# A change to a kernel

A Trainium2 kernel in raw Bass. Each change is traced through the code before it is run; then its result is given, and at the end why.

## The inputs

From the reference program:

~~~python
D_MODEL = 1024
BATCH = 1
SEQ = 256
DEPTH = 2
DEC_BATCH = 8
DEC_SEQ = 8
PAST_LEN = 1024
PAGE_SIZE = 128
D_MIX = D_MODEL
D_A = D_MIX // 2
H_A = 4
DV_A = D_A // H_A
DQK_A = DV_A // 2
D_B = D_MIX - D_A
H_B = 4
DK_B = D_B // H_B
DV_B = D_B // H_B
CONV_W = 4
CHUNK = 64
Q_BLOCK = 128
D_FF = 2816
N_EXPERTS = 8
TOP_K = 2
D_FF_E = 2816
ALPHA = (2 * DEPTH) ** 0.25
BETA_INIT = (8 * DEPTH) ** -0.25
LN_EPS = 1e-5
N_DENSE = (DEPTH + 1) // 2
N_MOE = DEPTH // 2
A_Q = 2 * H_A * DQK_A
A_K = 2 * H_A * DQK_A
A_V = H_A * DV_A
B_QKV = 3 * D_B
B_BETA = H_B
B_DECAY = H_B
B_GATE = D_B
D_IN = A_Q + A_K + A_V + B_QKV + B_BETA + B_DECAY + B_GATE
SPLIT_IDX = (A_Q, A_Q + A_K, A_Q + A_K + A_V, A_Q + A_K + A_V + B_QKV,
             A_Q + A_K + A_V + B_QKV + B_BETA, A_Q + A_K + A_V + B_QKV + B_BETA + B_DECAY)
kernel_name = 'hymba_diffattn_gdn_deepnorm_adaln_step'
~~~

The reference program's inputs, by name, type and shape:

~~~text
x_prompt: float32 [1, 256, 1024]
x_sample: float32 [8, 8, 1024]
cache_k: float32 [2, 80, 128, 4, 128]
cache_v: float32 [2, 80, 128, 4, 128]
state_conv: float32 [2, 8, 3, 1536]
state_delta: float32 [2, 8, 4, 128, 128]
page_table: int32 [8, 8]
c_prompt: float32 [1, 1024]
c_sample: float32 [8, 1024]
w_in: float32 [2, 1024, 3592]
w_out: float32 [2, 1024, 1024]
lam_params: float32 [2, 4, 64]
subln_a: float32 [2, 128]
conv_w: float32 [2, 4, 1536]
a_log: float32 [2, 4]
dt_bias: float32 [2, 4]
norm_b: float32 [2, 128]
ada_w: float32 [2, 1024, 6144]
ada_b: float32 [2, 6144]
ln1_g: float32 [2, 1024]
ln1_b: float32 [2, 1024]
ln2_g: float32 [2, 1024]
ln2_b: float32 [2, 1024]
dense_w_up: float32 [1, 1024, 5632]
dense_w_down: float32 [1, 2816, 1024]
moe_router: float32 [1, 1024, 8]
moe_router_b: float32 [1, 8]
moe_w_up: float32 [1, 8, 1024, 5632]
moe_w_down: float32 [1, 8, 2816, 1024]
~~~

## The kernel

This version passes the check below. Parts that the changes do not touch are left out, as marked.

~~~python
from contextlib import ExitStack
import math
import numpy as np
import concourse.bass as bass
from concourse import mybir
ALU = mybir.AluOpType
ACT = mybir.ActivationFunctionType
AX = mybir.AxisListType
F32 = mybir.dt.float32
I32 = mybir.dt.int32
P = 128
D = 1024
KT = D // P
SEQ = 256
# ... lines 15 to 134 left out
def trunk_kernel(nc, x_p, x_s, cache_k, cache_v, st_conv, st_delta, ptab, c_p, c_s, w_in, w_out, lam_p,
# ... lines 136 to 138 left out
    with ExitStack() as ctx:
# ... lines 140 to 143 left out
        ps = ctx.enter_context(nc.psum_tensor("ps", [P, 8, 512], F32))
# ... lines 145 to 175 left out
        onesm = sb("onesm", [P, P])
        mean1 = sb("mean1", [P, P])
# ... lines 178 to 212 left out
        Gb_e, bbs, DT, LT, QK, LM, X, XT, PP, rT, rr, vn, kd, qd, oG, sG = [g4() for _ in range(16)]
        off[0] = 0
        Gb_e1, bbs1, QK1, XT1, qd1, kd1 = [g4() for _ in range(6)]
# ... lines 216 to 226 left out
        Sel, SelG = [cut(3 * XN).rearrange("p (a t) -> p a t", a=3) for _ in range(2)]
# ... lines 228 to 231 left out
        silS, ffr = [piece(512) for _ in range(2)]
# ... lines 233 to 247 left out
        s_adE = sem("mod_rows")
        s_adT = sem("mod_turned")
# ... lines 250 to 442 left out
        def _(sp):
# ... lines 444 to 516 left out
                            for j in (j0, j0 + 1):
                                c, part, q = j // 4, j // 2 % 2, j % 2
                                w0, W = BGROUPS[c]
                                p = turn_of(0, j)
                                slot(p, moe_slot(p, 4, W), ups[0][4 * P * q:4 * P * (q + 1), part * FF + w0:part * FF + w0 + W])
                            for j in (j0, j0 + 1):
                                c, part, q = j // 8, j // 4 % 2, j % 4
                                w0, W = GROUPS[c]
                                p = turn_of(1, j)
                                slot(p, moe_slot(p, 2, W), ups[1][2 * P * q:2 * P * (q + 1), part * FF + w0:part * FF + w0 + W])
                        for d0 in range(0, 12, 2):
                            for x in range(2):
                                for d in (d0, d0 + 1):
                                    f0, nf = (2 * d, 2) if d < 10 else (10 + d, 1)
                                    p = turn_of(x, 24 + d)
                                    slot(p, moe_slot(p, nf, D), dns[x][f0 * P:(f0 + nf) * P, :])
        @block.gpsimd
        def _(pool):
            link = Chain(pool, s_cp)
            nc.gpsimd.memset(onesm[:], 1.0).then_inc(s_ones, 1)
            nc.gpsimd.memset(mean1[:], 1.0 / D).then_inc(s_ones, 1)
            nc.gpsimd.memset(cols[:, 0:1], LN_EPS).then_inc(s_ones, 1)
            nc.gpsimd.memset(cols[:, 1:2], 1e-6).then_inc(s_ones, 1)
            nc.gpsimd.memset(cols[:, 2:3], -0.5 * math.log(P)).then_inc(s_ones, 1)
            nc.gpsimd.memset(cols[:, 3:4], 1.0).then_inc(s_ones, 1)
            nc.gpsimd.memset(small[:], 0.0).then_inc(s_ones, 1)
            nc.gpsimd.memset(siluC[:], 0.0).then_inc(s_ones, 1)
            nc.gpsimd.memset(wba[:, DEPTH * KT:, :], 0.0).then_inc(s_ones, 1)
            nc.gpsimd.memset(wr[:, KT:, :], 0.0).then_inc(s_ones, 1)
            pool.wait_ge(s_pt, 16)
            def store(dst, src):
                pool.dma_start(dst, src).then_inc(s_out, 16)
            for l in range(DEPTH):
                if l > 0:
                    pool.wait_ge(s_mB, 3 * l)
                    pool.wait_ge(s_out, 16 * 8 * l)
                nc.gpsimd.memset(qbd[:], 0.0).then_inc(s_qbz, 1)
                def pages(s):
                    for p in range(NPG):
                        pg = pool.value_load(pt_sb[0:1, bass.ds(s * NPG + p, 1)], min_val=0, max_val=NPOOL - 1)
                        if p >= 4 or not isinstance(s, int) or s > 0 or l > 0:
                            pool.wait_ge(s_kt, 64 * l + s * NPG + p - 3)
                        pool.dma_start(kring[:, p % 4, :], cache_k[l, bass.ds(pg, 1)].rearrange("o k h d -> (o k) (h d)")
                                       ).then_inc(s_kf[p % 4], 16)
                pages(0)
                with pool.Fori(1, NSEQ) as s:
                    pages(s)
                pool.wait_ge(s_va, 2 * (l + 1))
                store(v_p[l, 0].rearrange("(a p) h d -> p a (h d)", p=P), va[:, 0:2, :])
                store(v_s[l].rearrange("s t h d -> (s t) (h d)"), va[0:NS, 2, :])
                pool.wait_ge(s_kst, l + 1)
                store(k_p[l, 0].rearrange("(a p) h d -> p a (h d)", p=P), kst[:, 0:2, :])
                store(k_s[l].rearrange("s t h d -> (s t) (h d)"), kst[0:NS, 2, :])
                pool.wait_ge(s_tailc, l + 1)
                store(cv_p[l, 0], rowb[0:3, :])
                store(cv_s[l].rearrange("s r n -> (s r) n"), rowb[3:27, :])
                pool.wait_ge(s_gor, 3 * l + 2)
                pool.wait_ge(s_mB, 3 * l + 2)
                pool.dma_start(Ss, st_delta[l].rearrange("s h k v -> k s h v")).then_inc(s_S0, 16)
                pool.wait_ge(s_gSc, 34 * l + 2)
                store(dl_p[l, 0].rearrange("h k v -> k h v"), Sp[:])
                pool.wait_ge(s_gSc, 34 * l + 34)
                store(dl_s[l].rearrange("s h k v -> k s h v"), Ss)
            pool.wait_ge(s_y, 3)
            store(y_p[0].rearrange("(a p) n -> p a n", p=P), yrow[:, 0:2, :])
            store(y_s.rearrange("s t n -> (s t) n"), yrow[0:NS, 2, :])
            pool.wait_ge(s_out, 16 * 18)
        @block.tensor
        def _(pe):
            mm, tr = nc.tensor.matmul, nc.tensor.transpose
            def ln(n):
                for k in range(KT):
                    pe.wait_ge(s_lnin, KT * n + k + 1)
                    m = mm(ps[:, 0, 0:NTOK], mean1[:], xT[:, k, :], start=(k == 0), stop=(k == KT - 1))
                m.then_inc(s_mean, 1)
                for k in range(KT):
                    if k % 2 == 0:
                        pe.wait_ge(s_sq, 4 * n + k // 2 + 1)
                    m = mm(ps[:, 1, 0:NTOK], mean1[:], sq[:, k, :], start=(k == 0), stop=(k == KT - 1))
                m.then_inc(s_var, 1)
# ... lines 597 to 602 stand in the diff
                        m = mm(ps[:, b + o, 0:n], w[:, k, o * P:(o + 1) * P], rhs[:, k, 0:n],
                               start=(first and k == 0), stop=(last and k == nk - 1))
                return m
            def narrow(w, b):
                for k in range(KT):
                    g = 32 * (k % 4)
                    m = mm(ps[g:g + 32, b, 0:NTOK], w[:, k:k + 4, :].rearrange("p k n -> p (k n)"), hT[:, k, :],
                           start=(k < 4), stop=(k >= 4))
                m.then_inc(s_nar, 1)
            def narrow_rows(n, b):
                pe.wait_ge(s_narc, n + 1)
                for t, (c0, nt) in enumerate(TILES):
# ... lines 615 to 620 stand in the diff
                for j in range(UP):
                    b = 4 * (j % 2)
                    if j >= 2:
                        pe.wait_ge(s_ff, nff + j - 1)
                    w = take(pos + 2 * j, e)
                    two_tiles(w, b, rhs, n).then_inc(s_chunk, 1)
                    w = take(pos + 2 * j + 1, e)
                    two_tiles(w, b + 2, rhs, n).then_inc(s_chunk, 1)
                pe.wait_ge(s_ff, nff + UP)
            def dense():
                up(POS_MLP[0], 0, 0, hT, NTOK)
                for d in range(4):
                    for i, (f0, nf) in enumerate(DN_ROWS):
                        w = take(POS_MLP[0] + 2 * UP + 3 * d + i)
                        for o in range(2):
                            for k in range(nf):
                                m = mm(ps[:, 2 * d + o, 0:NTOK], w[:, k, o * P:(o + 1) * P], ff[:, f0 + k, :],
                                       start=(i == 0 and k == 0), stop=(i == 2 and k == nf - 1))
                        m.then_inc(s_chunk, 1 + (MLP_POS - MLP_CH if d == 3 and i == 2 else 0))
            def take_moe(p, i, nk, W):
                pe.wait_ge(*moe_full(p, i))
                return moe_slot(p, nk, W)
            def pack(ci, cj, i):
                N = places(ci, cj)[3]
                pe.wait_ge(s_prep, i + 1)
                for k in range(KT):
                    pe.wait_ge(s_fa, KT * i + k + 1)
                    for t in range(3):
                        m = mm(ps[:, k, 0:N], hrow[:, t, k * P:(k + 1) * P], Sel[:, t, 0:N], start=(t == 0), stop=(t == 2))
                    m.then_inc(s_xeT, 1)
            def big_slot(ci, j, i, h):
                halves = BIG[ci][0]
                t0, n = halves[h]
                c, part, q = j // 4, j // 2 % 2, j % 2
                W = BGROUPS[c][1]
                if q == 0:
                    if part == 0:
                        pe.wait_ge(s_bs, 2 + 12 * i + 2 * c + h)
                    else:
                        pe.wait_ge(s_bf, 2 + 12 * i + 2 * c + h)
                w = take_moe(turn_of(0, j), i, 4, W) if h == 0 else moe_slot(turn_of(0, j), 4, W)
                for kk in range(4):
                    k = 4 * q + kk
                    if j < 2 and h == 0:
                        pe.wait_ge(s_xe, KT * i + max(k + 1, 2))
                    for t in range(W // P):
                        m = mm(ps[:, 2 * part + t // 2, 256 * (t % 2):256 * (t % 2) + n], w[:, kk, t * P:(t + 1) * P], XE[:, k, t0:t0 + n],
                               start=(k == 0 and t % 2 == 0), stop=(k == KT - 1 and t % 2 == 1))
                        if len(halves) == 1 and k == 0 and t == 0:
                            m.then_inc(s_bh, 1)
                if len(halves) == 1:
                    m.then_inc(s_chunk, 1)
                elif h == 1:
                    m.then_inc(s_chunk, 1 + 2 * q)
                elif q == 1:
                    m.then_inc(s_bh, 1)
            def small_slot(ci, cj, j, i):
                M, G = SMALL[cj]
                so = places(ci, cj)[2]
                c, part, q = j // 8, j // 4 % 2, j % 4
                W = GROUPS[c][1]
                if q == 0:
                    pe.wait_ge(s_sf, 1 + 3 * i + c)
                w = take_moe(turn_of(1, j), i, 2, W)
                for kk in range(2):
                    k = 2 * q + kk
                    if j == 0 and kk == 0:
                        pe.wait_ge(s_xe, KT * (i + 1))
                    x = XE[:, k, so:so + M]
                    if G == 1:
                        for t in range(W // P):
                            m = mm(ps[:, 4 + 2 * part + t // 4, (t % 4) * P:(t % 4 + 1) * P], w[:, kk, t * P:(t + 1) * P], x,
                                   start=(k == 0 and t % 4 == 0), stop=(k == KT - 1 and (t % 4 == 3 or t == W // P - 1)))
                    elif G == 4 and c == 2:
                        for r in range(2):
                            for g in range(4 - 2 * r):
                                m = mm(ps[M * g:M * (g + 1), 4 + part, P * r:P * (r + 1)], x, w[:, kk, 512 * r + P * g:512 * r + P * (g + 1)],
                                       start=(k == 0 and r == 0), stop=(k == KT - 1 and (r == 1 or g >= 2)))
                    else:
                        n = W // G
# ... lines 701 to 789 left out
                        pe.wait_ge(s_sf, 1 + 3 * (i + 1))
                        turn_small(cj, 2, i)
                    for d in (d0, d0 + 1):
                        down_small(cj, d, i)
                gates(ci, cj, i)
                combine(ci, cj, i)
            pe.wait_ge(s_tab, N_TABLES)
            pe.wait_ge(s_ones, 10)
            for b, n in enumerate((100, 96, 64, 72)):
                m = tr(ps[:, 0, b * P:b * P + n], vrow[0:n, b, :], ident[0:n, 0:n])
            m.then_inc(s_vecT, 1)
            for k in range(KT):
                if k >= 4:
                    pe.wait_ge(s_lnin, k - 3)
                for t, (c0, nt) in enumerate(TILES):
                    m = tr(ps[:, 1 + k % 4, c0:c0 + nt], xrow[0:nt, t, k * P:(k + 1) * P], ident[0:nt, 0:nt])
                m.then_inc(s_xt, 1)
            pe.wait_ge(s_silc, 1)
            def ada_rows(l, q, k, bank):
                pos = ada_pos(l, q, k)
                pe.wait_ge(*full(pos))
                for g in range(4):
                    m = mm(ps[32 * g:32 * g + 32, bank, :], siluC[:, k, :], ring[:, pos % RING, 512 * g:512 * (g + 1)],
                           start=(k == 0), stop=(k == KT - 1))
                m.then_inc(s_chunk, 1)
            def ada_turn(l, q, bank):
                pe.wait_ge(s_adE, 3 * l + q + 1)
                out = ps[:, bank, 0:144].rearrange("p (g t j) -> p g t j", g=4, t=4)
                for t in range(4):
                    m = mm(out[:, :, t, :], mrow[:, t * P:(t + 1) * P],
                           ident.rearrange("p (g j) -> p g j", g=4)[:, :, 0:9], start=True, stop=True)
                m.then_inc(s_adT, 1)
            for k in range(KT):
                ada_rows(0, 0, k, 6)
                if k == 1:
                    ln(0)
            ada_turn(0, 0, 5)
            for l in range(DEPTH):
                if l > 0:
                    ln(4 * l)
                pe.wait_ge(s_hist, 16 * (l + 1))
                for f in range(12):
                    m = tr(ps[:, 7, 24 * f:24 * f + 24], rowb[0:24, f * P:(f + 1) * P], ident[0:24, 0:24])
                m.then_inc(s_histT, 1)
                if l == 0:
                    pe.wait_ge(s_tab2, N_LATE)
                    pe.wait_ge(s_modev, 2)
                h_ready(2 * l)
                for c in range(N_WIN):
                    w = take(POS_WIN[l] + c)
                    if c == 3:
                        pe.wait_ge(s_histc, l + 1)
                    if c >= 4:
                        pe.wait_ge(s_pev, N_WIN * l + c - 3)
                    two_tiles(w, 2 * (c % 4), hT).then_inc(s_chunk, 1)
                pe.wait_ge(s_pev, N_WIN * (l + 1))
                narrow(wba[:, l * KT:, :], 6)
                for c in range(2):
                    w = take(POS_VO[l] + c)
                    for t, (c0, nt) in enumerate(TILES):
                        for k in range(KT):
                            m = mm(ps[0:nt, 3 * c + t, 0:CH], hT[:, k, c0:c0 + nt], w[:, k, :],
                                   start=(k == 0), stop=(k == KT - 1))
                    m.then_inc(s_chunk, 1)
                    if c == 0:
                        narrow_rows(l, 7).then_inc(s_ba, 1)
                pe.wait_ge(s_va, 2 * (l + 1))
                for t, (c0, nt) in enumerate(TILES):
                    for h in range(H):
                        m = tr(ps[0:nt, t, h * P:(h + 1) * P], pA[:, 4 + h, c0:c0 + nt], ident)
                m.then_inc(s_kT, 1)
                pe.wait_ge(s_pev, N_WIN * (l + 1))
                for f in range(12):
                    m = tr(ps[0:27, 3 + f // 4, (f % 4) * P:(f % 4 + 1) * P], tail[:, f, :], ident)
                m.then_inc(s_tailT, 1)
                pe.wait_ge(s_histc, l + 1)
                pe.wait_ge(s_bae, l + 1)
                for b in range(4):
                    pe.wait_ge(s_l2q, 4 * l + b + 1)
                    if b == 1:
# ... lines 870 to 875 stand in the diff
                units = [(h, qt) for h in range(H) for qt in range(2)]
                def scores(u):
# ... lines 878 to 883 stand in the diff
                    if u >= 2:
                        pe.wait_ge(s_pM, 8 * l + u - 1)
                    for m_ in range(2):
                        r = slice(64 * m_, 64 * m_ + 64)
                        m = mm(ps[:, 2 * (u % 2) + m_, 0:nk], pA[r, h, qt * P:(qt + 1) * P],
                               pA[r, 4 + h, 0:nk], start=True, stop=True)
                    m.then_inc(s_pS, 1)
                scores(0)
                for u, (h, qt) in enumerate(units):
                    if u + 1 < 8:
                        scores(u + 1)
                    for k in range(2 * (u % 4), 2 * (u % 4) + 2):
                        ada_rows(l, 1 + u // 4, k, 6 + u // 4)
                    pe.wait_ge(s_pA, 8 * l + u + 1)
                    if u >= 1:
                        pe.wait_ge(s_pTc, 8 * l + u)
                    for kb in range(qt + 1):
                        m = tr(ps[:, 4, kb * P:(kb + 1) * P], scb[:, u % 2, kb * P:(kb + 1) * P], ident)
                    m.then_inc(s_pT, 1)
                    pe.wait_ge(s_pTc, 8 * l + u + 1)
                    if u >= 1:
                        pe.wait_ge(s_pO, 8 * l + u)
                    for kb in range(qt + 1):
                        m = mm(ps[:, 5, 0:P], va[:, kb, h * P:(h + 1) * P], ptr[:, u % 2, kb * P:(kb + 1) * P],
                               start=(kb == 0), stop=(kb == qt))
                    m.then_inc(s_pV, 1)
                    if u % 4 == 0 and u:
                        ada_turn(l, 1, 6)
                ada_turn(l, 2, 7)
                pe.wait_ge(s_pO, 8 * (l + 1))
                def turn_key(i, n):
                    g = NPAIR * l + i
                    pe.wait_ge(s_kf[n % 4], 16 * (4 * g + n // 4 + 1))
                    if not (l == 0 and isinstance(i, int) and i == 0 and n < 2):
                        pe.wait_ge(s_ktA, 16 * g + n - 1)
                    for h in range(H):
                        m = tr(ps[:, n % 2, h * P:(h + 1) * P], kring[:, n % 4, h * P:(h + 1) * P], ident)
                    m.then_inc(s_kt, 1)
                def score_page(i, n):
                    g = NPAIR * l + i
                    a, p = n // NPG, n % NPG
                    if n == 0:
                        turn_key(i, 0)
                    if n + 1 < 2 * NPG:
                        turn_key(i, n + 1)
                    if n == 0:
                        pe.wait_ge(s_qb, g + 1)
                        if not (l == 0 and isinstance(i, int) and i == 0):
                            pe.wait_ge(s_sM, g)
                    pe.wait_ge(s_ktA, 16 * g + n + 1)
                    for h in range(H):
                        m = mm(ps[32 * h:32 * h + 32, 2 + p // 4, (p % 4) * P:(p % 4 + 1) * P], qbd[:, a, h, :],
                               ktb[:, n % 2, h * P:(h + 1) * P], start=(a == 0 and p % 4 == 0), stop=(a == 1 and p % 4 == 3))
                    m.then_inc(s_kmm, 1)
                def score_new():
                    for a in range(2):
                        for h in range(H):
                            m = mm(ps[32 * h:32 * h + 32, 4, 0:NS], qbd[:, a, h, :], pA[:, 4 + h, SEQ:NTOK], start=(a == 0), stop=(a == 1))
                    m.then_inc(s_sS, 1)
                def turn_probs(i):
                    g = NPAIR * l + i
                    pe.wait_ge(s_sP, g + 1)
                    if isinstance(i, int) and i == 0:
                        pe.wait_ge(*mods(l, 1))
                    if not (l == 0 and isinstance(i, int) and i == 0):
                        pe.wait_ge(s_sO, g)
                    for p in range(NPG):
                        tr(ps[:, 5 + p // 4, (p % 4) * P:(p % 4 + 1) * P], scb[:, 0, p * P:(p + 1) * P], ident)
                    tr(ps[0:64, 4, P:2 * P], scb[:, 0, PAST:PAST + NS], ident).then_inc(s_sT, 1)
                def value_page(i, n):
                    g = NPAIR * l + i
                    a, p = n // NPG, n % NPG
                    if n == 0:
                        pe.wait_ge(s_sTc, g + 1)
                        pe.wait_ge(s_sTd, g + 1)
                    out = lambda h: ps[32 * h:32 * h + 32, 7 - 2 * a, 0:P]
                    pe.wait_ge(s_vf[p], 16 * (2 * g + a + 1))
                    for h in range(H):
                        m = mm(out(h), ptb[:, p, 32 * h:32 * h + 32], vring[:, p, h * P:(h + 1) * P], start=(p == 0), stop=False)
                    m.then_inc(s_vd, 1)
                    if p == NPG - 1:
                        for h in range(H):
                            m = mm(out(h), ptb[0:NS, 8, 32 * h:32 * h + 32], va[0:NS, 2, h * P:(h + 1) * P], start=False, stop=True)
                        m.then_inc(s_sV, 1)
                def turn_out(i):
                    g = NPAIR * l + i
                    for a in range(2):
                        pe.wait_ge(s_ob, 2 * g + a + 1)
                        m = mm(ps[:, 6, 32 * a:32 * (a + 1)], ob[:, a, :], C[:, C_PAIR + 32 * a:C_PAIR + 32 * (a + 1)],
                               start=True, stop=True)
                    m.then_inc(s_oT, 1)
                def pair(i):
                    for n in range(LEAD):
                        score_page(i + 1, n)
                    turn_probs(i)
                    for n in range(LEAD, LEAD + 2):
                        score_page(i + 1, n)
                    for n in range(2 * NPG):
                        value_page(i, n)
                        if n + LEAD + 2 < 2 * NPG:
                            score_page(i + 1, n + LEAD + 2)
                            if n + LEAD + 2 == 2 * NPG - 1:
                                score_new()
                    turn_out(i)
                for n in range(2 * NPG):
                    score_page(0, n)
                score_new()
                pair(0)
                with pe.Fori(1, NPAIR - 1) as i:
                    pair(i)
                turn_probs(NPAIR - 1)
                for n in range(2 * NPG):
                    value_page(NPAIR - 1, n)
                turn_out(NPAIR - 1)
                def next_rows(ks):
                    if l == 0:
                        for k in ks:
# ... lines 1001 to 1011 stand in the diff
                def prepare(T):
                    c0, nt = TILES[T]
                    smp = T == 2
                    triT = C[0:nt, C_TRIS:C_TRIS + nt] if smp else tri
                    same = C[0:nt, C_SAME:C_SAME + nt] if smp else onesm[:]
                    gcol = small[0:nt, 24 + 4 * T:28 + 4 * T]
                    bcol = small[0:nt, 36 + 4 * T:40 + 4 * T]
                    mm(ps[0:nt, 0, 0:4], triT, gcol, start=True, stop=True)
                    mm(ps[0:nt, 0, 4:8], same, gcol, start=True, stop=True)
                    for h in range(H):
                        mm(ps[:, 1, h * P:h * P + nt], gcol[:, h:h + 1].to_broadcast([nt, P]), triT, start=True, stop=True)
                    for h in range(H):
                        m = mm(ps[:, 2, h * P:h * P + nt], bcol[:, h:h + 1].to_broadcast([nt, P]), ident[0:nt, 0:nt],
                               start=True, stop=True)
                    m.then_inc(s_gG, 1)
                    kT = pB[:, 4:8, c0:c0 + nt]
                    qT = pB[:, 0:4, c0:c0 + nt]
                    for h in range(H):
                        mm(ps[0:nt, 3, h * P:h * P + nt], kT[:, h, :], kT[:, h, :], start=True, stop=True)
                    for h in range(H):
                        mm(ps[0:nt, 4, h * P:h * P + nt], kT[:, h, :], qT[:, h, :], start=True, stop=True)
                    for h in range(H):
                        m = tr(ps[0:nt, 5, h * P:(h + 1) * P], kT[:, h, :], ident)
                    m.then_inc(s_gK, 1)
                def levels(tiles):
                    nt = TILES[tiles[0]][1]
                    lev = 3 if tiles[0] == 2 else 7
                    w = len(tiles)
                    for v in range(lev):
# ... lines 1041 to 1046 stand in the diff
                            else:
                                pe.wait_ge(s_g2c, i0 - w + 1)
                            for h in range(H):
                                m = mm(ps[0:nt, LEVEL_BANKS[T][0], h * P:h * P + nt], LM_[0:nt, h, :], X_[0:nt, h, :],
                                       start=True, stop=True)
                            m.then_inc(s_g1, 1)
# ... lines 1053 to 1058 stand in the diff
                                    mm(ps[0:nt, LEVEL_BANKS[T][1], h * P:h * P + nt], XT_[0:nt, h, :], PP_[0:nt, h, :],
                                       start=True, stop=True)
                            for h in range(H):
                                m = mm(ps[0:nt, LEVEL_BANKS[T][2], h * P:h * P + nt], PP_[0:nt, h, :], XT_[0:nt, h, :],
                                       start=True, stop=True)
                            m.then_inc(s_g2, 1)
                def outputs(T):
                    c0, nt = TILES[T]
                    n = 3 * l + T
# ... lines 1068 to 1074 stand in the diff
                            for s in range(NSEQ):
                                g = 32 * (s % 4)
# ... lines 1077 to 1082 stand in the diff
                                m = mm(ps[:, 6, h * P + 64 * b:h * P + 64 * b + 64], Rsb[:, 512 * b + h * P:512 * b + (h + 1) * P],
                                       C[:, C_KQ:C_KQ + 64], start=True, stop=True)
                    else:
                        if T == 1:
                            pe.wait_ge(s_gSc, 34 * l + 1)
                        for h in range(H):
                            m = mm(ps[:, 1, h * P:h * P + nt], Sp[:, h, :], kT[:, h, :], start=True, stop=True)
# ... lines 1090 to 1103 stand in the diff
                        for h in range(H):
                            m = mm(ps[:, 5, h * P:(h + 1) * P], c3(kd_, P)[0:nt, h, :], c3(vn, P)[0:nt, h, :], start=True, stop=True)
                        m.then_inc(s_gS, 1)
                    for h in range(H):
                        m = mm(ps[:, 4, h * P:h * P + nt], c3(vn, P)[0:nt, h, :], c3(QK_, nt)[0:nt, h, :], start=True, stop=smp)
                        if not smp:
                            m = mm(ps[:, 4, h * P:h * P + nt], Sp[:, h, :], c3(qd_, nt)[:, h, :], start=False, stop=True)
                    m.then_inc(s_gO, 1)
                    if smp:
                        for h in range(H):
                            pe.wait_ge(s_gkm, H * l + h + 1)
                            if h >= 2:
                                pe.wait_ge(s_gSc, 34 * l + 2 + 8 * (h - 1))
                            for s in range(NSEQ):
                                m = mm(ps[:, (5, 2)[h % 2] + s // 4, (s % 4) * P:(s % 4 + 1) * P],
# ... lines 1119 to 1128 stand in the diff
                levels((0, 1))
# ... lines 1130 to 1140 stand in the diff
                    w = take(POS_WO[l] + c)
                    two_tiles(w, 2 * c, mixT).then_inc(s_chunk, 1)
                ln(4 * l + 1)
                ln(4 * l + 2)
                h_ready(2 * l + 1)
                if l == 0:
                    dense()
                else:
                    narrow(wr, 7)
                    narrow_rows(DEPTH, 6).then_inc(s_rt, 1)
                    for t, (c0, nt) in enumerate(TILES):
                        for k in range(KT):
                            m = tr(ps[0:nt, 2 * t + k // 4, (k % 4) * P:(k % 4 + 1) * P], hT[:, k, c0:c0 + nt], ident)
                    m.then_inc(s_hrT, 1)
                    pe.wait_ge(s_sel, 1)
                    for t, (c0, nt) in enumerate(TILES):
                        for u in range(t + 1):
                            nu = TILES[u][1]
                            mm(ps[0:nt, 7, 8 * t:8 * t + 8], onesm[0:nu, 0:nt] if u < t else tri[0:nt, 0:nt], route[0:nu, 0, u, 0:NE],
                               start=(u == 0), stop=(u == t))
                    for u, (c0, nu) in enumerate(TILES):
                        m = mm(ps[:, 7, 24:32], onesm[0:nu, :], route[0:nu, 0, u, 0:NE], start=(u == 0), stop=(u == 2))
                    m.then_inc(s_pos, 1)
                    pe.wait_ge(s_hr, 4)
                    pe.wait_ge(s_route, 2)
                    with pe.Fori(0, PAIRS) as i:
                        by_pair(pe, *classes(pe, i), lambda ci, cj: experts(ci, cj, i))
                ln(4 * l + 3)
            pe.wait_ge(s_lnin, KT * 8 + KT)
            for t, (c0, nt) in enumerate(TILES):
                for k in range(KT):
                    m = tr(ps[0:nt, 2 * t + k // 4, (k % 4) * P:(k % 4 + 1) * P], xT[:, k, c0:c0 + nt], ident)
                m.then_inc(s_yT, 1)
        @block.scalar
        def _(act):
            A = nc.scalar.activation
            link = Chain(act, s_ca)
            def ln_exp_table():
                nc.scalar.preload_act_table_set("natural_log_exp_and_others")
            def ln_stats(n):
                for p in range(4):
                    act.wait_ge(s_xc, 4 * n + p + 1)
                    A(sq[:, 2 * p:2 * p + 2, :], xc[:, 2 * p:2 * p + 2, :], ACT.Square).then_inc(s_sq, 1)
                act.wait_ge(s_var, n + 1)
                link(A(lnv[:], ps[:, 1, 0:NTOK], ACT.Ln, bias=cols[:, 0:1]))
                A(rstd[:, 0, :], lnv[:], ACT.Exp, scale=-0.5).then_inc(s_rstd, 1)
            def ln_mod(n, l, half):
                if n > 0:
                    ln_stats(n)
                act.wait_ge(*mods(l, half))
                for k in range(KT):
                    act.wait_ge(s_xn, 4 * n + k // 2 + 1)
                    A(hT[:, k, 0:SEQ], xc[:, k, 0:SEQ], ACT.Identity, scale=mod[:, l, 24 * half + 8 + k, 0:1],
                      bias=mod[:, l, 24 * half + k, 0:1]).then_inc(s_h, 1)
            def ln_post(n, l, half):
                ln_stats(n)
                for k in range(KT):
                    act.wait_ge(s_xn, 4 * n + k // 2 + 1)
                    c = 32 * half + 8 * l + k
                    A(xT[:, k, :], xc[:, k, :], ACT.Identity, scale=vecT[:, 2, c:c + 1],
                      bias=vecT[:, 2, c + 16:c + 17]).then_inc(s_lnin, 1)
            def rinv(out, psum, scale, bias, last):
                act.wait_ge(*last)
                link(A(lnv[:, 0:psum.shape[-1]], psum, ACT.Ln, scale=scale, bias=cols[:, 1:2]))
                return A(out, lnv[:, 0:psum.shape[-1]], ACT.Exp, scale=-0.5, **({"bias": bias} if bias is not None else {}))
            for k in range(RING):
                pos = ada_pos(0, 0, k)
                nc.scalar.dma_start(ring[:, pos % RING, :], ada_src(0, 0, k)).then_inc(full(pos)[0], 16)
            act.wait_ge(s_vecT, 1)
            act.wait_ge(s_ones, 10)
            cps = ps[:, 0, 3 * P:3 * P + 72]
            A(vecT[:, 0, 0:100], ps[:, 0, 0:100], ACT.Copy).then_inc(s_vec, 1)
            A(vecT[:, 1, 0:96], ps[:, 0, P:P + 96], ACT.Copy).then_inc(s_vec, 1)
            A(vecT[:, 2, 0:64], ps[:, 0, 2 * P:2 * P + 64], ACT.Copy).then_inc(s_vec, 1)
            link(A(siluC[:, :, 0:1], cps[:, 0:8].rearrange("p (k o) -> p k o", o=1), ACT.Silu))
            A(siluC[:, :, 1:9], cps[:, 8:72].rearrange("p (s k) -> p k s", k=8), ACT.Silu).then_inc(s_silc, 1)
            ln_exp_table()
            def mod_rows(l, q, bank):
                act.wait_ge(s_chunk, ada_pos(l, q, KT - 1) + 1)
                if l or q:
                    act.wait_ge(s_adT, 3 * l + q)
                A(mrow, ps[:, bank, :], ACT.Copy).then_inc(s_adE, 1)
            act.wait_ge(s_tab2, N_LATE)
            ln_stats(0)
            for l in range(DEPTH):
# ... lines 1226 to 1236 left out
                for c in range(N_WIN):
# ... lines 1238 to 1242 left out
                    elif c < 10:
# ... lines 1244 to 1385 left out
                def outputs(T):
                    c0, nt = TILES[T]
                    n = 3 * l + T
                    smp = T == 2
                    if smp:
# ... lines 1391 to 1394 left out
                    if smp:
# ... lines 1396 to 1403 left out
                    if smp:
# ... lines 1405 to 1446 left out
                def silu_small(cj, c, i):
# ... lines 1448 to 1453 left out
                    elif G == 4 and c == 2:
# ... lines 1455 to 1512 left out
        def _(dve):
# ... lines 1514 to 1562 left out
            for l in range(DEPTH):
# ... lines 1564 to 1581 left out
                for f in range(12):
# ... lines 1583 to 1585 left out
                    smp = pB[:, f, 3 + SEQ:3 + SEQ + 88].rearrange("p (s r) -> p s r", r=11)
# ... lines 1587 to 1590 left out
                    link(V.tensor_scalar(out_s, smp[:, :, 0:DSEQ], wc(0), None, ALU.mult))
                    for i in range(1, CW):
                        m = V.scalar_tensor_tensor(out=out_p, in0=pB[:, f, i:i + SEQ], scalar=wc(i), in1=out_p, op0=ALU.mult, op1=ALU.add)
                        m = V.scalar_tensor_tensor(out=out_s, in0=smp[:, :, i:i + DSEQ], scalar=wc(i), in1=out_s, op0=ALU.mult, op1=ALU.add)
# ... lines 1595 to 1852 left out
                def ff_small(cj, c, i):
# ... lines 1854 to 1860 left out
                    elif G == 4 and c == 2:
# ... lines 1862 to 1996 left out
~~~

## The check

Each version is built for the chip and then run in the instruction-level simulator with its race detector on. The run must end, and the outputs must be finite and agree with the reference within bounds. A version can fail by a data race, a semaphore race, a deadlock, NaN or inf, wrong values, a read of memory that it has not written, or a refusal by the build. The simulator fills memory that was never written with NaN and refuses most reads of bytes that still belong to an earlier tile.

## Change 1, to the kernel above

~~~diff
--- before.py
+++ after.py
@@ -597,6 +597,9 @@
             def take(pos, e=0):
                 pe.wait_ge(*full(pos, e))
                 return chunk(pos)
+            def fill(n, b):
+                for _ in range(n):
+                    mm(ps[:, b, 0:P], onesm[:], mean1[:], start=True, stop=True)
             def two_tiles(w, b, rhs, n=NTOK, nk=KT, first=True, last=True):
                 for o in range(2):
                     for k in range(nk):
@@ -615,6 +618,7 @@
                     m = mm(ps[0:nt, b, 8 * t:8 * t + 8], lnv[:, c0:c0 + nt], C[:, C_GRP:C_GRP + 8], start=True, stop=True)
                 return m
             def h_ready(m):
+                fill(14, 3)
                 pe.wait_ge(s_h, KT * (m + 1))
                 pe.wait_ge(s_hs, m + 1)
             def up(pos, e, nff, rhs, n):
@@ -870,6 +874,8 @@
                         pe.wait_ge(s_tailc, l + 1)
                     if b >= 2:
                         pe.wait_ge(s_l2r, 4 * l + b - 1)
+                    if b == 3:
+                        fill(2, 3)
                     for o in range(2):
                         m = mm(ps[:, 6 - 2 * (b % 2) + o, 0:NTOK], onesm[:], ctmp[:, o, :], start=True, stop=True)
                     m.then_inc(s_l2s, 1)
@@ -878,6 +884,7 @@
                     h, qt = units[u]
                     nk = P * (qt + 1)
                     if u == 0:
+                        fill(8, 3)
                         pe.wait_ge(s_kst, l + 1)
                         pe.wait_ge(s_tailc, l + 1)
                         pe.wait_ge(s_l2r, 4 * (l + 1))
@@ -1001,11 +1008,14 @@
                             ada_rows(1, 0, k, 7)
                 for h in range(H):
                     next_rows(((), (), (0,), (1, 2))[h])
+                    if l:
+                        fill((0, 2, 6, 8)[h], 7)
                     pe.wait_ge(s_oq, H * l + h + 1)
                     if h >= 2:
                         pe.wait_ge(s_or, H * l + h - 1)
                     mm(ps[:, h % 2, 0:NTOK], onesm[:], ctmp[:, h % 2, :], start=True, stop=True).then_inc(s_os, 1)
                 next_rows((3, 4, 5))
+                fill(6 if l == 0 else 20, 2)
                 pe.wait_ge(s_or, H * (l + 1))
                 pe.wait_ge(s_bt, l + 1)
                 pe.wait_ge(s_l2d, 4 * (l + 1))
@@ -1041,6 +1051,12 @@
                         for x, T in enumerate(tiles):
                             i0 = 17 * l + (14 if T == 2 else 0) + w * v + x
                             LM_, X_ = c3(PREP[T][8], nt), c3(PREP[T][9], nt)
+                            if T == 2:
+                                fill(2 if v else 9, 1 if v else 7)
+                            elif v == 0 and x == 1:
+                                if l == 0:
+                                    pe.wait_ge(s_adE, 4)
+                                fill(16, 7)
                             pe.wait_ge(s_lm, i0 + 1)
                             if v == 0:
                                 pe.wait_ge(s_gE, 3 * l + T + 1)
@@ -1053,6 +1069,8 @@
                         for x, T in enumerate(tiles):
                             i0 = 17 * l + (14 if T == 2 else 0) + w * v + x
                             XT_, PP_ = c3(PREP[T][3], nt), c3(PREP[T][10], nt)
+                            if T == 2:
+                                fill(1, 1)
                             pe.wait_ge(s_g1c, i0 + 1)
                             if v < lev - 1:
                                 for h in range(H):
@@ -1068,7 +1086,9 @@
                     smp = T == 2
                     Gb_, bbs_, QK_, XT_, qd_, kd_ = PREP[T][:6]
                     kT = pB[:, 4:8, c0:c0 + nt]
+                    spare = 0 if smp else 6
                     if smp:
+                        fill(4, spare)
                         pe.wait_ge(s_S0, 16 * (l + 1))
                         pe.wait_ge(s_kq, l + 1)
                         for h in range(H):
@@ -1077,6 +1097,7 @@
                                 m = mm(ps[g:g + 32, 1 + s // 4, h * P:(h + 1) * P],
                                        kqp[:, h, s:s + 2, :].rearrange("p s j -> p (s j)"), Ss[:, s, h, :], start=True, stop=True)
                         m.then_inc(s_kqS, 1)
+                        fill(3, spare)
                         pe.wait_ge(s_kqc, l + 1)
                         for h in range(H):
                             for b in range(2):
@@ -1090,14 +1111,17 @@
                     m.then_inc(s_gR, 1)
                     if l == 0 and T == 0:
                         ada_turn(1, 0, 0)
+                    fill(4 if smp or (l == 0 and T == 0) else 7, spare)
                     pe.wait_ge(s_gRc, n + 1)
                     for h in range(H):
                         m = tr(ps[0:nt, 2, h * P:(h + 1) * P], c3(rT, nt)[:, h, :], ident)
                     m.then_inc(s_gRt, 1)
+                    fill(2, spare)
                     pe.wait_ge(s_gr, n + 1)
                     for h in range(H):
                         m = mm(ps[0:nt, 3, h * P:(h + 1) * P], c3(XT_, nt)[0:nt, h, :], c3(rr, P)[0:nt, h, :], start=True, stop=True)
                     m.then_inc(s_gV, 1)
+                    fill(2, spare)
                     pe.wait_ge(s_gv, n + 1)
                     if not smp:
                         pe.wait_ge(s_gkd, n + 1)
@@ -1119,10 +1143,13 @@
                                        kdm[h % 2][s // 4][0:nt, (s % 4) * P:(s % 4 + 1) * P],
                                        c3(vn, P)[0:nt, h, :], start=True, stop=True)
                             m.then_inc(s_gS, 1)
+                    if not smp:
+                        fill(4, spare)
                     pe.wait_ge(s_goq, n + 1)
                     mm(ps[:, 7, 0:H * nt], onesm[:], sG[:, 0:H * nt], start=True, stop=True).then_inc(s_gos, 1)
                 prepare(0)
                 next_rows((6, 7))
+                fill(8 if l == 0 else 20, 6)
                 pe.wait_ge(s_lm, 17 * l + 1)
                 pe.wait_ge(s_gkd, 3 * l + 1)
                 prepare(1)
@@ -1130,11 +1157,13 @@
                 pe.wait_ge(s_g2c, 17 * l + 14)
                 outputs(0)
                 outputs(1)
+                fill(14, 6)
                 pe.wait_ge(s_mB, 3 * l + 2)
                 prepare(2)
                 levels((2,))
                 pe.wait_ge(s_g2c, 17 * l + 17)
                 outputs(2)
+                fill(10, 0)
                 pe.wait_ge(s_mB, 3 * (l + 1))
                 pe.wait_ge(s_mA, H * (l + 1))
                 for c in range(4):
~~~

### Trace

1. The diff, in order.
- `fill(n, b)` issues n matmuls of `onesm` by `mean1` into `ps[:, b, 0:P]`, with `start=True, stop=True` and no increment.
- `h_ready`: 14 into bank 3.
- The l2 loop at `b == 3`: 2 into bank 3.
- `scores(0)`: 8 into bank 3.
- The `s_oq` loop, layer 1: 0, 2, 6, 8 into bank 7. After it: 6 or 20 into bank 2.
- `levels`: for T = 2, 9 into bank 7 at v = 0 or 2 into bank 1 later, plus 1 into bank 1 in the second half. For x = 1, v = 0, 16 into bank 7, behind `pe.wait_ge(s_adE, 4)` in layer 0.
- `outputs`: several fills into `spare`, 6 for T = 0, 1 and 0 for T = 2.
- After `prepare(0)` and after `outputs(1)`: bank 6. After `outputs(2)`: bank 0.

2. Operands. Both are [P, P] F32 SBUF tensors written by the gpsimd memsets, and PE waits `s_ones` 10 before its first transposes, ahead of every fill. The shape is K = 128, M = 128, N = 128, 512 bytes in one bank. Nothing reads the products and no semaphore count moves. Three things can go wrong: another engine still reading the bank, live data in it, or an open accumulation whose bits are cleared. The Trainium skill's PSUM page says a `first_mm` matmul clears the written bits of the whole bank in the quadrants it writes, and that two engines in one bank and quadrant collide. So each bank is judged whole.

3. `h_ready`, bank 3. In layer 0 the x transposes used `1 + k % 4`, bank 3 for k = 2 and 6. Is it evacuated? `ln(0)` waits `s_lnin` up to 8 before `h_ready(0)`. For `h_ready(1)` the output projection wrote bank 3 at c = 1, and `ln(1)` waits `s_lnin` 9 to 16, the residual of all eight banks. For layer 1, `ln(3)` waits 25 to 32 after `dense`, and `ln(4)` follows. The `ln` groups use banks 0 and 1, the history transposes bank 7. No group is open in bank 3.

4. The l2 loop. The statistics alternate between banks 6, 7 and 4, 5. Bank 3 last held tail transposes, `3 + f // 4` with f = 0 to 3. The `s_tailc` wait, `l + 1`, precedes the b = 3 fill. The value projection at c = 1 also used bank 3, and `s_va` at `2 * (l + 1)` was waited earlier. At `u == 0` the bank is still free, since banks 2 and 3 are first written by `scores(1)`. The ada groups in banks 6 and 7 begin later. Closed.

5. The `s_oq` loop, bank 7. In layer 0, `next_rows` opens `ada_rows(1, 0, k, 7)` at k = 0 and closes it at k = 7 after `prepare(0)`. A fill there would clear its bits and lose partial sums. The line is `if l:`, so layer 0 emits none. In layer 1 `next_rows` issues nothing. Bank 7 last held value output for a = 0 (`7 - 2 * a`), and `turn_out` waits `s_ob` for both a, the evacuation. Closed as far as printed.

6. Bank 2 after the loop. It held scores of pages 0 to 3. `turn_probs(NPAIR - 1)` waits `s_sP`, the probabilities made from them, and PE does not touch bank 2 again before this fill. The layer 0 group in bank 7 is untouched. Closed.

7. Bank 6 after `prepare(0)`. Its last writer is `turn_out`, whose consumer feeds the head outputs that `s_oq` squares. All four `s_oq` counts and `s_or` at `H * (l + 1)` come first. `prepare` uses banks 0 to 5. In layer 0 the open group has just ended, in bank 7. Closed.

8. `levels((0, 1))`, x = 1, v = 0, bank 7. In layer 0, is the modulation result still there? `mod_rows` copies it and increments `s_adE`. The earlier increments are three for layer 0, so count 4 is (1, 0), exactly the wait. Could that wait deadlock? The scalar engine needs `s_chunk` of k = 7, incremented after `next_rows((6, 7))`, and `s_adT` 3, from `ada_turn(0, 2, 7)`. Both are earlier in PE order. The place of that `mod_rows` among ACT's instructions is left out; if it stood behind a later level or output the wait would hang. The printed code requires it only before `ada_turn(1, 0, 0)` in `outputs(0)`. This stays open.

9. Do the levels own bank 7? `LEVEL_BANKS` is left out. The earlier code passed with all levels in layer 0 run with no `s_adE` wait, while bank 7 could still hold modulation rows needing evacuation, so use of bank 7 by them would already have been ordered by other waits. In layer 1 bank 7 had its reader closed by `s_ob`.

10. `outputs(0)` and `outputs(1)`, bank 6. The printed matmuls use banks 1, 2, 3, 5, 4 and 7; bank 6 appears only in the sample branch. If levels use it, `pe.wait_ge(s_g2c, 17 * l + 14)` comes first: v = 6, x = 1 gives i0 = 13, count 14. `s_g1c` was waited inside. The 14 fills after `outputs(1)` meet the same state. Layer 0's `ada_turn` writes bank 0, untouched here.

11. `levels((2,))`. At v = 0 the 9 fills go to bank 7, last used by `s_gos` of T = 1; `s_mB` at `3 * l + 2` was waited before `prepare(2)`, after that sum was consumed. Bank 1 holds the broadcast decays of `prepare(2)`. Its first fill is in the second half of v = 0, after `s_lm`, `s_gE` at `3 * l + 3` and `s_g1c`. The waits name the decay exponentials and the masked matrix built from them. Whether bank 1 is one of this tile's level banks is not printed.

12. `outputs(2)`, bank 0. `prepare(2)` put columns 0:8 there. The printed sample branch uses banks 1, 2, 6, 3, 4, 5 and 7, never 0. Could a reader of the totals still run? No `s_gkd` wait is made for T = 2, but `s_gE`, `s_lm` and the last `s_g2c` are. The column reads feed those exponentials; the exact last reader is left out. Sample states land in banks 5, 6 and 2, 3. The final 10 fills repeat bank 0, before `two_tiles` at c = 0 starts it afresh.

13. Weighing. Every printed bank use leaves the filled bank idle, and the one open group, bank 7 in layer 0, is avoided by `if l:`. The riskiest new access is the fill of bank 7 in `levels`, closed against a race by `pe.wait_ge(s_adE, 4)`. What remains is a hang if ACT makes that copy late, and a race if a left-out reader of bank 0 or 1 runs late. Neither is shown by the printed lines, so the forecast is a pass.

Verdict before the run: it passes the check (chance of passing: 77 in 100).

### Result

The version passed the check. It also gave the right result on a Trainium2 chip.

## Why change 1 passed

A near version failed with a data race:

~~~text
PsumBankConflict: PSUM bank conflict (core 0): PE WRITE(ps) and the earlier Activation READ(ps) both use PSUM bank 7, partitions 0-31, and nothing orders them: the earlier instruction is Activation instruction #240 and engine PE is only synchronized with Activation instructions through #239.
Prior Instruction I-18007 : ACT Activation wait:S[mod_turned]>=3 out=[dt.float32@arena_set+1536:[[6212, 128], [1, 512]]] in=[dt.float32@ps_set+3584:[[4096, 128], [1, 512]], 0, 1, 0] func=ActivationFunctionType.Copy  update:S[mod_rows]++1
[cut]
~~~

From that version to this one:

~~~diff
--- before.py
+++ after.py
@@ -1055,4 +1055,6 @@
                                 fill(2 if v else 9, 1 if v else 7)
                             elif v == 0 and x == 1:
+                                if l == 0:
+                                    pe.wait_ge(s_adE, 4)
                                 fill(16, 7)
                             pe.wait_ge(s_lm, i0 + 1)
~~~

The easiest place to break is bank 7 in layer 0. `ada_rows(1, 0, k, 7)` builds a modulation row there, closed by `next_rows((6, 7))`, and ACT then copies the bank with `A(mrow, ps[:, bank, :], ACT.Copy).then_inc(s_adE, 1)`. The new `fill(16, 7)` writes the bank soon after. The three layer 0 copies bring `s_adE` to 3, so this copy makes it 4, and `pe.wait_ge(s_adE, 4)` puts the fill behind the read.

The near version lacks that wait. Its message names an Activation read at `ps_set+3584`, which is bank 7 (7 × 512), waiting `mod_turned` 3 (`3 * l + q` with l = 1, q = 0) and incrementing `mod_rows`. PE was synchronized only through Activation #239, and the copy is #240. Before the change, the printed wait for this copy came in `ada_turn(1, 0, 0)`, ahead of the bank 7 matmul on `sG`.

The deciding rule is the message's and the Trainium skill's PSUM page: accesses by two engines to one bank and quadrant must be ordered. The page adds that `first_mm` clears the bits of the bank, so `if l:` keeps fills out of the open layer 0 group.

The trace in hindsight. The forecast was right. Steps 5 and 8 decided it: the bank 7 group is closed before the layer 0 fill, and count 4 of `s_adE` belongs to the (1, 0) copy.

Step 11 is false where it puts the first bank 1 fill "after `s_lm`, `s_gE` at `3 * l + 3` and `s_g1c`". `fill(1, 1)` stands before `pe.wait_ge(s_g1c, i0 + 1)`, so at v = 0 only `s_lm` and `s_gE` precede it.

The pass settles step 8's hang doubt and, for this run, the late readers of banks 0 and 1. Steps 9, 11 and 12 rested on the left-out `LEVEL_BANKS` and ACT or DVE lines; step 5 assumed the consumer behind `s_ob`, and step 7 the consumer of what `turn_out` writes.

To carry over. When dummy matmuls are added to keep PE busy, find for each target PSUM bank the last reader on another engine and the wait that covers it before the fill, not merely before the next real use. Also check that no accumulation group is open in that bank and quadrant.
